# A change to a kernel

A Trainium2 kernel in Tile for eight cores. Each change is traced through the code before it is run; then its result is given, and at the end why.

## The inputs

From the reference program:

~~~python
D_MODEL = 1024
BATCH = 1
SEQ = 1024
DEPTH = 2
GRID_W = 64
CTX_LEN = 256
N_MIXERS = 4
ATT_HEADS = 8
ATT_DK = 64
ATT_DV = 2 * ATT_DK
ATT_QK_WIDTH = ATT_HEADS * 2 * ATT_DK
ATT_WIDTH = ATT_HEADS * ATT_DV
Q_BLOCK = 128
ROPE_BASE = 10000.0
CONF_WIDTH = D_MODEL
CONF_KW = 31
SC_WIDTH = D_MODEL
SC_KW = 3
POOL_WIDTH = D_MODEL
POOL_WINDOWS = (2, 4, 8, 16)
POOL_GROUP = POOL_WIDTH // len(POOL_WINDOWS)
DEEPNORM_ALPHA = (2 * DEPTH) ** 0.25
DEEPNORM_BETA = (8 * DEPTH) ** -0.25
LN_EPS = 1e-5
kernel_name = "hybrid_interleaved_diffusion_block"
_drawn_inputs = setup_float32
def setup_float32(seed: int = 0) -> dict:
    key = jax.random.key(0)
    ks = iter(jax.random.split(key, 64))
    nrm = lambda shape, s: jax.random.normal(next(ks), shape, jnp.float32) * s
    nA, nB, nC, nD = (_layers_of_kind(k) for k in range(N_MIXERS))
    D = D_MODEL
    return {
        "x": nrm((BATCH, SEQ, D), 1.0),
        "c": nrm((BATCH, D), 1.0),
        "ctx": nrm((BATCH, CTX_LEN, D), 1.0),
        "c_ctx": nrm((D,), 1.0),
        "mod_w": nrm((DEPTH, D, 3 * D), D ** -0.5),
        "mod_b": nrm((DEPTH, 3 * D), 0.02),
        "ln_g": 1.0 + nrm((DEPTH, D), 0.05),
        "ln_b": nrm((DEPTH, D), 0.02),
        "attn_w_in": nrm((nA, D, 2 * ATT_QK_WIDTH + 2 * ATT_WIDTH), D ** -0.5),
        "attn_w_out": nrm((nA, ATT_WIDTH, D), ATT_WIDTH ** -0.5 * DEEPNORM_BETA),
        "attn_lambda_q1": nrm((nA, ATT_DK), 0.1),
        "attn_lambda_k1": nrm((nA, ATT_DK), 0.1),
        "attn_lambda_q2": nrm((nA, ATT_DK), 0.1),
        "attn_lambda_k2": nrm((nA, ATT_DK), 0.1),
        "attn_subln_g": 1.0 + nrm((nA, ATT_DV), 0.05),
        "conf_w_in": nrm((nB, D, 3 * CONF_WIDTH), D ** -0.5),
        "conf_dw_w": nrm((nB, CONF_KW, CONF_WIDTH), CONF_KW ** -0.5),
        "conf_dw_b": nrm((nB, CONF_WIDTH), 0.02),
        "conf_ln_g": 1.0 + nrm((nB, CONF_WIDTH), 0.05),
        "conf_ln_b": nrm((nB, CONF_WIDTH), 0.02),
        "conf_w_out": nrm((nB, CONF_WIDTH, D), CONF_WIDTH ** -0.5 * DEEPNORM_BETA),
        "sc_w_in": nrm((nC, D, 4 * SC_WIDTH), D ** -0.5),
        "sc_conv_w": nrm((nC, SC_KW, SC_WIDTH), SC_KW ** -0.5),
        "sc_w_out": nrm((nC, SC_WIDTH, D), SC_WIDTH ** -0.5 * DEEPNORM_BETA),
        "pool_w_in": nrm((nD, D, 2 * POOL_WIDTH), D ** -0.5),
        "pool_w_group": nrm((nD, len(POOL_WINDOWS), POOL_GROUP, POOL_GROUP), POOL_GROUP ** -0.5),
        "pool_scale": 1.0 + nrm((nD, POOL_WIDTH), 0.1),
        "pool_w_out": nrm((nD, POOL_WIDTH, D), POOL_WIDTH ** -0.5 * DEEPNORM_BETA),
    }
def setup_float32(seed=0):
    import zlib
    import numpy as np
    out = dict(_drawn_inputs(seed))
    spreads = {}
    factors = {'mod_b': 5.643,
     'attn_lambda_q1': 200.0,
     'attn_lambda_q2': 45.952,
     'attn_lambda_k2': 23.464,
     'attn_subln_g': 8.0,
     'conf_dw_b': 8.0,
     'conf_ln_g': 8.0,
     'conf_ln_b': 29.984}
    for name, (base, spread) in spreads.items():
        noise = np.random.default_rng([zlib.crc32(name.encode()), seed]).standard_normal(out[name].shape)
        drawn = base * np.exp(spread * noise) if base else spread * noise
        out[name] = __import__('jax').numpy.asarray(drawn.astype(out[name].dtype))
    for name, factor in factors.items():
        out[name] = (out[name] * factor).astype(out[name].dtype)
    return out
def setup_inputs():
    return {k: jnp.asarray(v).astype(jnp.bfloat16) for k, v in setup_float32(0).items()}
~~~

## The kernel

This version passes the check below. Parts that the changes do not touch are left out, as marked.

~~~python
import math
import numpy as np
import ml_dtypes
import concourse.bass as bass
from concourse import mybir
from concourse.masks import make_identity
from concourse.libnrt import logical_to_physical_core_id, get_dma_mask_from_physical
BF = mybir.dt.bfloat16
F32 = mybir.dt.float32
AF = mybir.ActivationFunctionType
OP = mybir.AluOpType
AX = mybir.AxisListType
# ... lines 13 to 15 left out
EPS = 1e-5
# ... lines 17 to 52 left out
def kernel(tc, ins, outs):
    nc = tc.nc
    out = outs[0]
    pid = nc.partition_id()
# ... lines 57 to 60 left out
    with tc.sbuf_pool(name="sb", bufs=1) as sb, tc.sbuf_pool(name="wk", bufs=2) as wk, \
            tc.psum_pool(name="ps", bufs=1) as pp, \
            tc.manual_schedule(engines={mybir.EngineType.PE, mybir.EngineType.DVE, mybir.EngineType.Activation}):
        def S(shape, dt, name, tag=None):
            return sb.tile(shape, dt, name=name, tag=tag or name)
        def big():
            return pp.tile([128, 1024], F32, name="big", tag="big", bufs=2)
        def av(name):
            return pp.tile([128, 512], F32, name=name, tag="av", bufs=3)
        pre = [True]
        def misc(shape, dt):
            if pre[0]:
                return pp.tile(shape, dt, name="avm", tag="av", bufs=3)
            return pp.tile(shape, dt, name="misc", tag="misc", bufs=1)
        ld = nc.sync.dma_start
# ... lines 76 to 83 left out
        ld(out=xo[:], in_=ins["x"][0])
        nc.scalar.dma_start(out=ccol[:, 0:1], in_=ins["c"].rearrange("o p -> p o"))
        ld(out=ccol[:, 1:2], in_=ins["c_ctx"].rearrange("(p o) -> p o", o=1))
        nc.scalar.dma_start(out=mw0[:], in_=ins["mod_w"][0, :, 0:2048])
        ld(out=co[:], in_=ins["ctx"][0])
        ld(out=mbr[:], in_=ins["mod_b"].rearrange("l (i p) -> (l i) p", p=128))
        wact = S([1, 1], F32, "wact")
        nc.scalar.activation(wact[:], warm[0:1, 0:1], AF.Tanh)
        ident_t = S([128, 128], BF, "ident")
        make_identity(nc, ident_t[:])
        ident = ident_t[:]
# ... lines 95 to 99 left out
        def fill(n):
            fp_ = pp.tile([128, 512], F32, name="fill", tag="misc", bufs=1)
            for _ in range(n):
                nc.tensor.matmul(fp_[:], lhsT=warm[:, 0:128], rhs=warm[:], start=True, stop=True)
        fill(5)
        def fill_big(n):
            fp_ = big()
# ... lines 107 to 113 stand in the diff
        e4 = cb[:, 128:160]
        msk = cb[0:32, 160:164]
        sel = cb[0:32, 164:172]
        mm = nc.tensor.matmul
        negh = S([128, 1], F32, "negh")
        nc.gpsimd.memset(negh[:], -0.5)
        inv = S([128, 1], BF, "inv")
        nc.gpsimd.memset(inv[:], 1.0 / 1024)
        def tr(o, i, idn):
            mm(o, lhsT=i, rhs=idn, start=True, stop=True, is_transpose=True)
        xT = S([128, 8, 128], BF, "xT")
        cxT = S([128, 8, 32], BF, "cxT")
        def xtr(j):
            tps = pp.tile([128, 2, 128], BF, name="tps", tag="av", bufs=3)
            for i in range(2):
                k = 2 * j + i
                tr(tps[:, i, :], xo[:, 128 * k:128 * k + 128], ident)
            nc.vector.tensor_copy(xT[:, 2 * j:2 * j + 2, :], tps[:])
# ... lines 132 to 137 left out
        nc.vector.scalar_tensor_tensor(csl[:], cth[:], 1.0, chf[:], op0=OP.add, op1=OP.mult)
# ... lines 139 to 141 left out
        def modpart(n, mw, mps, w):
            for i in range(n):
                last = mm(mps[:, i * w:i * w + w], lhsT=mw[:, 128 * i:128 * i + 128], rhs=csl[:, 0:w], start=(i == 0), stop=True,
# ... lines 145 to 149 left out
        fill(1)
# ... lines 151 to 154 left out
        cps_ = pp.tile([128, 8, 32], BF, name="ctps", tag="av", bufs=3)
        for k in range(8):
            tr(cps_[:, k, :], co[:, 128 * k:128 * k + 128], ident[0:32, 0:32])
        nc.vector.tensor_copy(cxT[:], cps_[:])
        mbp = misc([128, 48], BF)
        tr(mbp[:], mbr[:], ident[0:48, 0:48])
# ... lines 161 to 164 left out
        fill(7)
        mcp0 = S([128, 8, 32], F32, "mcp0")
        with tc.collective(replica_groups=G, shared_outs=[xal[:], cal[:], mcp0[:]], sems=6) as cc:
            def agx(j):
                return cc.remote_dma_broadcast_einops(xall[j], xT[:, 2 * j:2 * j + 2, :], remote_sem=cc.sems[j],
# ... lines 170 to 172 left out
            n1, n2, n3 = agx(1), agx(2), agx(3)
            n4 = cc.remote_dma_broadcast_einops(cal[:], cxT[:], remote_sem=cc.sems[5], repeat="R p k f -> S p R k f")
            cc.wait_inc(cc.sems[0], n0, acquire=[xall[0]])
            fence0 = cc.wait_inc(cc.sems[4], nr, acquire=[mcp0[:]])
            cc.wait_inc(cc.sems[1], n1, acquire=[xall[1]])
            cc.wait_inc(cc.sems[2], n2, acquire=[xall[2]])
            cc.wait_inc(cc.sems[3], n3, acquire=[xall[3]])
            fence1 = cc.wait_inc(cc.sems[5], n4, acquire=[cal[:]])
        def after(inst, fence):
            tc.add_manual_dep(inst.ins, fence.ins.name, mybir.DependencyInfo(mybir.DependencyClass.Sync, mybir.DependencyReason.DATA))
        def ldl(fence, **kw):
            after(nc.sync.dma_start(**kw), fence)
        cos = S([128, 1024], BF, "cos")
        sin = S([128, 1024], BF, "sin")
        ldl(colev, out=wa[1][:], in_=wi[:, :, bass.ds(pid * 128 + 1024, 128)])
        ldl(colev, out=cb[:], in_=d_cb[:])
        ldl(colev, out=cos[:], in_=d_cos[:])
        ldl(colev, out=sin[:], in_=d_sin[:])
# ... lines 191 to 199 stand in the diff
        wci = ins["conf_w_in"][0].rearrange("(k p) n -> p k n", p=128)
        wc = [S([128, 3072], BF, f"wc{k}") for k in range(8)]
        vrow = S([33, 128], BF, "vrow")
        wcr = S([32, 128], BF, "wcr")
        ldl(fence0, out=vrow[0:8, :], in_=ins["conf_ln_g"].rearrange("o (k p) -> (o k) p", p=128))
        ldl(fence0, out=vrow[8:16, :], in_=ins["conf_ln_b"].rearrange("o (k p) -> (o k) p", p=128))
        ldl(fence0, out=vrow[16:24, :], in_=ins["ln_g"][0:1].rearrange("o (k p) -> (o k) p", p=128))
        ldl(fence0, out=vrow[24:32, :], in_=ins["ln_b"][0:1].rearrange("o (k p) -> (o k) p", p=128))
# ... lines 208 to 213 stand in the diff
            nc.vector.tensor_reduce(dst, src, axis=AX.X, op=OP.add)
            nc.vector.tensor_add(dst, dst, bias)
        def misc1(shape, dt):
            return pp.tile(shape, dt, name="misc", tag="misc", bufs=1)
        def gate_diag(l, g):
            gc = S([128, 8], F32, f"gatec{l}")
            nc.vector.tensor_scalar_mul(gc[:], g, 1.0 / ALPHA)
            gd = S([128, 8, 128], BF, f"gated{l}", "gated")
            for k in range(8):
                nc.vector.tensor_scalar_mul(gd[:, k, :], ident, gc[:, k:k + 1])
            W["gd", l] = gd
            W["gr", l] = S([128, 1024], BF, f"gater{l}", "gater")
        def gate_mm(l, h):
            ps = misc1([128, 512], F32)
            mm(ps[:], lhsT=onesb, rhs=W["gd", l][:, 4 * h:4 * h + 4, :].rearrange("p a b -> p (a b)"), start=True, stop=True)
            W["gps", l, h] = ps
        def gate_ev(l, h):
            nc.vector.tensor_copy(W["gr", l][:, 512 * h:512 * h + 512], W["gps", l, h][:])
        mc0 = S([128, 16, 2], F32, "mc0")
        modsum(mc0[:], mcp0[:].rearrange("p r (i w) -> p i w r", w=2), mbc[:, 0:16].unsqueeze(2).to_broadcast([128, 16, 2]))
        hx = [S([128, 1024], BF, f"hx{k}") for k in range(8)]
        hc = [S([128, 256], BF, f"hc{k}") for k in range(8)]
        qT = S([128, 1024], BF, "qT")
        kT = S([128, 1280], BF, "kT")
        qk0 = [big(), big()]
        qk1 = [av("qps1"), av("kps1")]
        def mod_x(k):
            xa = xall[k // 2]
            nc.vector.tensor_scalar(hx[k][:].rearrange("p (r f) -> p r f", r=8), xa[:, :, k % 2, 0:128],
                                    mc0[:, 8 + k, 0:1], mc0[:, k, 0:1], op0=OP.mult, op1=OP.add)
        def mod_c(k):
            nc.vector.tensor_scalar(hc[k][:].rearrange("p (r f) -> p r f", r=8), cal[:, :, k, :],
                                    mc0[:, 8 + k, 1:2], mc0[:, k, 1:2], op0=OP.mult, op1=OP.add)
        def proj(dst, w, h, kk):
            for k in kk:
                mm(dst[:, 0:512], lhsT=wa[w][:, k, :], rhs=hx[k][:, 512 * h:512 * h + 512], start=(k == 0), stop=(k == 7))
        qb = {}
        def evac(which, c, n=512):
            if (which, c // 512) not in qb:
                qb[which, c // 512] = tuple(wk.tile([128, 512], BF, name=nm, bufs=4) for nm in ("qb", "t1", "t2"))
            o = c % 512
            nc.scalar.copy(qb[which, c // 512][0][:, o:o + n], (qk0, qk1)[c // 512][which][:, o:o + n])
        def rope_cos(which, c, n=512, e=None):
            t, t1, _ = qb[which, c // 512]
            o = c % 512
            (e or nc.vector).tensor_tensor(out=t1[:, o:o + n], in0=t[:, o:o + n], in1=cos[:, c:c + n], op=OP.mult)
        def rope_mm(which, c, ps, n=512):
            o = c % 512
            mm(ps, lhsT=rm, rhs=qb[which, c // 512][0][:, o:o + n], start=True, stop=True)
            qb["ps", which, c] = ps
        def rope_sin(which, c, n=512):
            o = c % 512
            nc.vector.tensor_mul(qb[which, c // 512][2][:, o:o + n], qb["ps", which, c], sin[:, c:c + n])
# ... lines 267 to 290 left out
        rope_add(1, 0, 256)
        proj(qk1[1], 1, 1, (2,))
        rope_mm(1, 256, av("rk0")[:, 0:256], 256)
        rope_cos(1, 256, 256)
        rope_sin(1, 256, 256)
        rope_add(1, 256, 256)
        proj(qk1[1], 1, 1, (3,))
# ... lines 298 to 329 stand in the diff
        def rsqrt_(dst, var, eps):
            n = dst.shape[1]
            ve = wk.tile([128, 4], F32, name="ve")
            nc.vector.tensor_scalar_add(ve[:, 0:n], var, eps)
            nc.gpsimd.tensor_tensor(out=dst, in0=ve[:, 0:n], in1=negh[:].to_broadcast([128, n]), op=OP.pow)
        def fold_sg():
            sgc = S([128, 1], F32, "sgc")
            nc.vector.tensor_scalar_mul(sgc[:], sg[:], 0.8)
            nc.vector.tensor_scalar_mul(W["gr", 0][:], W["gr", 0][:], sgc[:])
        def prep_lambda():
            lpf = S([64, 2], F32, "lpf")
            nc.vector.tensor_mul(lpf[:, 0:1], lq[:, 0:1], lq[:, 1:2])
            nc.vector.tensor_mul(lpf[:, 1:2], lq[:, 2:3], lq[:, 3:4])
            W["lpf"] = lpf
        def lambda_exp(lps):
            le = S([128, 2], F32, "le")
            nc.scalar.activation(le[:], lps, AF.Exp)
            nlam = S([128, 1], F32, "nlam")
            nc.vector.scalar_tensor_tensor(nlam[:], le[:, 1:2], -0.2, le[:, 0:1], op0=OP.add, op1=OP.subtract)
            W["nlam"] = nlam
        def prep_vec():
            vps = pp.tile([128, 2048], BF, name="vps", tag="big", bufs=2)[:, 0:33]
            tr(vps, vrow[:], ident[0:33, 0:33])
            vcol = S([128, 33], F32, "vcol")
            nc.vector.tensor_copy(vcol[:], vps)
            W["vcol"] = vcol
        def prep_mod1():
            mc1 = S([128, 24], F32, "mc1")
            modsum(mc1[:], mcp1[:].rearrange("p r i -> p i r"), mbc[:, 24:48])
            vcol = W["vcol"]
            acol = S([128, 8], F32, "acol")
            bcol = S([128, 8], F32, "bcol")
# ... lines 362 to 364 left out
            W["acol"], W["bcol"] = acol, bcol
            gate_diag(1, mc1[:, 16:24])
        def prep_conv():
            wrep = S([32, 4, 4, 32], BF, "wrep")
            nc.vector.tensor_tensor(out=wrep[:], in0=wcr[:].rearrange("p (g c) -> p g c", g=4).unsqueeze(2).to_broadcast([32, 4, 4, 32]),
                                    in1=msk.unsqueeze(1).unsqueeze(3).to_broadcast([32, 4, 4, 32]), op=OP.mult)
            W["wrep"] = wrep
        def prep_conv2():
            wrep = W["wrep"]
            wps = big()[:, 0:32]
            for g in range(4):
                mm(wps[:, 8 * g:8 * g + 8], lhsT=wrep[:, g].rearrange("p s c -> p (s c)"), rhs=sel, start=True, stop=True)
# ... lines 377 to 379 left out
            nc.gpsimd.tensor_tensor(out=w4[:], in0=wcol[:].unsqueeze(2).to_broadcast([128, 32, 32]),
                                    in1=e4.unsqueeze(1).to_broadcast([128, 32, 32]), op=OP.mult)
            W["w4"] = w4
        def gfold(l, key, ks, e=nc.vector):
            def f():
                w = wo if l == 0 else W["wco"]
                for k in ks:
                    e.tensor_tensor(out=w[:, k, :], in0=w[:, k, :], in1=W["gr", l][:], op=OP.mult)
            return f
        def kctx():
            kcps = av("kc")[:, 0:256]
            for k in range(8):
                mm(kcps, lhsT=wa[1][:, k, :], rhs=hc[k][:], start=(k == 0), stop=(k == 7))
            nc.vector.tensor_copy(kT[:, 1024:1280], kcps)
        wo = S([128, 8, 1024], BF, "wo")
        def gate0_part():
            gmp = misc1([128, 10], F32)
            modpart(8, mwg, gmp, 1)
            mm(gmp[:, 8:10], lhsT=onesf[0:64, :], rhs=W["lpf"][:], start=False, stop=True, skip_group_check=True)
            colg = S([128, 10], F32, "mcolg")
            nc.vector.tensor_copy(colg[:], gmp[:])
            W["colg"] = colg
            gcp = S([128, 8, 8], F32, "gcp")
            W["gcp"] = gcp
            with tc.collective(replica_groups=G, shared_outs=[gcp[:]], sems=1) as cc:
                n = cc.remote_dma_broadcast_einops(gcp[:], colg[:, 0:8], remote_sem=cc.sems[0], repeat="R p f -> S p R f")
                fence2 = cc.wait_inc(cc.sems[0], n, acquire=[gcp[:]])
# ... lines 407 to 414 stand in the diff
            gate_diag(0, g0[:])
# ... lines 416 to 425 stand in the diff
        accs = {}
        def score(s):
            qh, kt = s // 10, s % 10
            sp = big()
            ks = slice(128 * kt, 128 * kt + 128)
            for m in range(2):
                hp = slice(64 * m, 64 * m + 64)
                mm(sp[:, 512 * m:512 * m + 512], lhsT=kT[hp, ks], rhs=qT[hp, 512 * qh:512 * qh + 512], start=True, stop=True)
            p = wk.tile([128, 1024], BF, name="pexp", bufs=4)[:] if s % 12 < 4 else px[:, s % 12 - 4, :]
            nc.scalar.activation(p, sp[:], AF.Exp, scale=0.125)
            pts[s] = p
# ... lines 437 to 440 left out
        def attend(s):
            qh, kt = s // 10, s % 10
            if kt == 0:
                accs[qh] = [av(f"acc{b}") for b in range(3)]
            p = pts[s]
            for i in range(8):
                c0 = 512 * (i % 2) + 128 * (i // 2)
                mm(slot(accs[qh], i), lhsT=p[:, c0:c0 + 128], rhs=vts[kt][:], start=(kt == 0 and i in (0, 1, 6)),
                   stop=(kt == 9), skip_group_check=True)
        def NB(b):
            return 3 if b < 2 else 2
        def view(acc, b):
            return acc[b][:, 0:129 * NB(b)].rearrange("p (a c) -> p a c", c=129)
        lm = S([128, 8], F32, "lm")
# ... lines 455 to 461 stand in the diff
        def lam_mix(i, a, b):
            t0 = wk.tile([128, 128], F32, name="t0", bufs=4)
            lc = 8 * (i // 4) + i % 4
            nc.scalar.activation(t0[:], a, AF.Copy, scale=lrs[:, lc:lc + 1])
            nc.vector.scalar_tensor_tensor(oo_[:, i, :], b, lm[:, i:i + 1], t0[:], op0=OP.mult, op1=OP.add)
        def combine0():
# ... lines 468 to 471 left out
            nc.vector.tensor_scalar_mul(lm[:, 0:4], lr[:, 4:8], W["nlam"][:])
            for i in range(4):
                lam_mix(i, slot(accs[0], 2 * i)[:, 0:128], slot(accs[0], 2 * i + 1)[:, 0:128])
        def sumsq(i, act=False):
            o = oo_[:, i, :]
            jk = wk.tile([128, 128], F32, name="jk")
            if act:
# ... lines 479 to 497 stand in the diff
                    c0 = 512 * m + 128 * i
                    mm(t[:, 129 * m:129 * m + 129], lhsT=pts[10 + kt][:, c0:c0 + 128], rhs=vts[kt][:],
                       start=(kt == 0 and m == 0), stop=(kt == 9), skip_group_check=True)
        def pair_row(i):
            t = accs[1, i]
            lr2 = lrs[:, 8:16].rearrange("p (m q) -> p m q", m=2)
            nc.vector.reciprocal(lr2[:, :, i], t[:, 0:258].rearrange("p (a c) -> p a c", c=129)[:, :, 128])
            nc.vector.tensor_scalar_mul(lm[:, 4 + i:5 + i], lrs[:, 12 + i:13 + i], W["nlam"][:])
        def pair_mix(i):
            t = accs[1, i]
            lam_mix(4 + i, t[:, 0:128], t[:, 129:257])
            sumsq(4 + i)
            rsqrt_(rs[:, 4 + i:5 + i], ss[:, 4 + i:5 + i], EPS)
        def safe_attention():
            qz = S([128, 2, 128], BF, "qz", "jk0")
            nc.vector.memset(qz[:], 0.0)
            with tc.For_i(0, 8) as qt:
                for m in range(2):
                    hp = slice(64 * m, 64 * m + 64)
                    nc.vector.tensor_copy(qz[hp, m, :], qT[hp, bass.ds(qt * 128, 128)])
                ls = wk.tile([128, 4], F32, name="ls")
                mx = wk.tile([128, 4], F32, name="mxs")
                acc = av("sacc")
                for m in range(2):
                    sa, sc = big(), big()
                    q = qz[:, m, :]
                    mm(sa[:, 0:512], lhsT=q, rhs=kT[:, 0:512], start=True, stop=True)
                    mm(sa[:, 512:1024], lhsT=q, rhs=kT[:, 512:1024], start=True, stop=True)
                    mm(sc[:, 0:256], lhsT=q, rhs=kT[:, 1024:1280], start=True, stop=True)
                    nc.vector.tensor_reduce(mx[:, 0:1], sa[:], axis=AX.X, op=OP.max)
                    nc.vector.tensor_reduce(mx[:, 1:2], sc[:, 0:256], axis=AX.X, op=OP.max)
                    nc.vector.tensor_tensor(out=mx[:, 2:3], in0=mx[:, 0:1], in1=mx[:, 1:2], op=OP.max)
                    nc.vector.tensor_scalar_mul(mx[:, 3:4], mx[:, 2:3], -0.125)
                    pa = wk.tile([128, 1024], BF, name="pa", tag="pexp", bufs=4)
                    pb = wk.tile([128, 1024], BF, name="pb", tag="pexp", bufs=4)
                    nc.scalar.activation(pa[:], sa[:], AF.Exp, scale=0.125, bias=mx[:, 3:4])
                    nc.scalar.activation(pb[:, 0:256], sc[:, 0:256], AF.Exp, scale=0.125, bias=mx[:, 3:4])
                    for k2 in range(5):
                        tpp = misc([128, 2, 128], BF)
                        for i in range(2):
                            kt = 2 * k2 + i
                            tr(tpp[:, i, :], pa[:, 128 * kt:128 * kt + 128] if kt < 8 else pb[:, 128 * (kt - 8):128 * (kt - 8) + 128], ident)
                        pT = wk.tile([128, 2, 128], BF, name="pT", tag="t1", bufs=4)
                        nc.vector.tensor_copy(pT[:], tpp[:])
                        for i in range(2):
                            mm(acc[:, 256 * m:256 * m + 129], lhsT=pT[:, i, :], rhs=vts[2 * k2 + i][:],
                               start=(k2 == 0 and i == 0), stop=(k2 == 4 and i == 1))
                    nc.vector.reciprocal(ls[:, m:m + 1], acc[:, 256 * m + 128:256 * m + 129])
                nc.vector.tensor_mul(ls[:, 2:3], ls[:, 1:2], W["nlam"][:])
                t0 = wk.tile([128, 128], F32, name="st0", tag="t0", bufs=4)
                nc.vector.tensor_scalar_mul(t0[:], acc[:, 0:128], ls[:, 0:1])
                oo = wk.tile([128, 128], F32, name="so", tag="t0", bufs=4)
                nc.vector.scalar_tensor_tensor(oo[:], acc[:, 256:384], ls[:, 2:3], t0[:], op0=OP.mult, op1=OP.add)
                jk = wk.tile([128, 128], F32, name="sjk", tag="jk")
# ... lines 552 to 564 stand in the diff
        proj(qk1[1], 1, 1, range(4, 8))
        for k in range(1, 8):
# ... lines 567 to 612 stand in the diff
        gate_ev(0, 0)
        score(16)
        score(17)
        attend(6)
        gate_mm(0, 1)
        attend(7)
        gate_ev(0, 1)
# ... lines 620 to 698 stand in the diff
            n1 = cc.remote_dma_broadcast_einops(mcp1[:], col1[:], remote_sem=cc.sems[1], repeat="R p f -> S p R f")
            fence3 = cc.wait_inc(cc.sems[0], n, acquire=[yA[:]])
# ... lines 701 to 710 stand in the diff
        g1r = S([128, 1024], BF, "ln_g1", "cos")
        b1r = S([128, 1024], BF, "ln_b1", "sin")
        ldl(fence3, out=g1r[:], in_=ins["ln_g"][1].partition_broadcast(128))
        ldl(fence3, out=b1r[:], in_=ins["ln_b"][1].partition_broadcast(128))
        GR = ((0, 512), (512, 384), (896, 128))
        xps = [av(f"xp{g}") for g in range(3)]
        for ps, (c0, n) in zip(xps, GR):
            mm(ps[:, 0:n], lhsT=ident, rhs=xo[:, c0:c0 + n], start=True, stop=False)
        prep_conv2()
# ... lines 720 to 726 stand in the diff
        nc.vector.memset(u4[:, :, 0:16], 0.0)
        nc.vector.memset(u4[:, :, 1036:1056], 0.0)
# ... lines 729 to 735 stand in the diff
        for h in range(2):
            mm(W["gps1"][h], lhsT=onesb, rhs=W["gd", 1][:, 4 * h:4 * h + 4, :].rearrange("p a b -> p (a b)"),
               start=True, stop=True)
        fill(4)
        mv0 = S([128, 2], F32, "mv0")
        nc.vector.bn_aggr(mv0[:], st0[:])
        nmu0 = S([128, 1], F32, "nmu0")
        rst0 = S([128, 1], F32, "rst0")
        rsqrt_(rst0[:], mv0[:, 1:2], EPS / (ALPHA * ALPHA))
# ... lines 745 to 747 left out
        nc.vector.tensor_scalar(xc[1][:, 0:384], xps[1][:, 0:384], mv0[:, 0:1], None, op0=OP.subtract)
        nc.scalar.activation(xc[1][:, 384:512], xps[2][:, 0:128], AF.Identity, bias=nmu0[:])
        dg0 = S([128, 128], BF, "dg0")
        nc.vector.tensor_scalar_mul(dg0[:], ident, rst0[:])
        h1 = [S([128, 128], BF, f"h1_{k}") for k in range(8)]
        tbm = misc1([128, 512], F32)
        tb = {0: tps2[0][:, 0:128], 1: tps2[0][:, 128:256], 2: tbm[:, 0:128], 3: tbm[:, 128:256],
              6: tbm[:, 256:384], 7: tbm[:, 384:512], 4: xps[2][:, 0:128], 5: xps[2][:, 128:256]}
        for k in tb:
            mm(tb[k], lhsT=xc[k // 4][:, 128 * (k % 4):128 * (k % 4) + 128],
               rhs=dg0[:], start=(k in (0, 2, 4)), stop=True, skip_group_check=True)
        for k in range(8):
            if (k // 2) % 2:
                nc.scalar.activation(h1[k][:], tb[k], AF.Identity, scale=acol[:, k:k + 1], bias=bcol[:, k:k + 1])
            else:
                nc.vector.tensor_scalar(h1[k][:], tb[k], acol[:, k:k + 1], bcol[:, k:k + 1], op0=OP.mult, op1=OP.add)
        for h in range(2):
            nc.vector.tensor_copy(W["gr", 1][:, 512 * h:512 * h + 512], W["gps1"][h])
# ... lines 766 to 768 left out
        nc.gpsimd.tensor_tensor(out=x1[:], in0=x1[:], in1=g0r[:], op=OP.mult)
        nc.gpsimd.tensor_tensor(out=x1[:], in0=x1[:], in1=b0r[:], op=OP.add)
        uT = S([128, 8, 128], BF, "uT", "hx2")
        for j in range(2):
            gg = av("gg")
            gas = (av("ga0"), av("ga1"))
            for dst, base, ii in ((gg, 1024, (0, 1, 2, 3)), (gas[0], 0, (0, 1)), (gas[1], 0, (2, 3))):
                for k in range(8):
                    for i in ii:
                        c0 = base + 128 * (4 * j + i)
                        mm(dst[:, 128 * (i - ii[0]):128 * (i - ii[0]) + 128], lhsT=wc[k][:, c0:c0 + 128], rhs=h1[k][:],
# ... lines 780 to 782 left out
            for e in range(2):
                nc.vector.scalar_tensor_tensor(uT[:, 4 * j + 2 * e:4 * j + 2 * e + 2, :].rearrange("p a b -> p (a b)"),
                                               th[:, 256 * e:256 * e + 256], 1.0, gas[e][:, 0:256], op0=OP.add, op1=OP.mult)
# ... lines 786 to 792 left out
        gfold(1, 1, range(8))()
        zs = S([128, 8, 128], BF, "zs", "hx3")
        for j in range(2):
            gg = av("zz")
            for i in range(4):
                c0 = 2048 + 128 * (4 * j + i)
                for k in range(8):
                    mm(gg[:, 128 * i:128 * i + 128], lhsT=wc[k][:, c0:c0 + 128], rhs=h1[k][:], start=(k == 0), stop=(k == 7))
            nc.scalar.activation(zs[:, 4 * j:4 * j + 4, :].rearrange("p a b -> p (a b)"), gg[:], AF.Silu)
        cv = S([128, 8, 128], BF, "cv", "hx4")
        sq = S([128, 8, 128], BF, "sq", "hx6")
        stp = misc1([128, 8, 2], F32)
        def stats(hs):
            for k in range(hs.start, hs.stop):
                for a, src in enumerate((cv, sq)):
                    mm(stp[:, k, a:a + 1], lhsT=src[:, k, :], rhs=inv[:], start=(k == 0 and a == 0), stop=True,
                       skip_group_check=True)
        prev = None
        for t0_, n in ((0, 512), (512, 384), (896, 128)):
            cps = av("conv")
            for j in range(8):
                for g in range(4):
                    mm(cps[32 * g:32 * g + 32, 0:n], lhsT=w4[:, 8 * g + j, :], rhs=u4[:, g, t0_ + 4 * j:t0_ + 4 * j + n],
                       start=(j == 0), stop=(j == 7), tile_position=(0, 32 * g), skip_group_check=True)
            if prev is not None and prev.start == 0:
# ... lines 818 to 836 left out
        nc.vector.tensor_reduce(me[:], sta[:].rearrange("p r a -> p a r"), axis=AX.X, op=OP.add)
        meb = S([128, 1], BF, "meb")
        nc.scalar.copy(meb[:], me[:, 0:1])
        nm2 = S([128, 1], F32, "nm2")
        nc.vector.scalar_tensor_tensor(nm2[:], me[:, 0:1], -1.0, me[:, 0:1], op0=OP.mult, op1=OP.mult)
        va = S([128, 1], F32, "va")
        nc.vector.scalar_tensor_tensor(va[:], me[:, 1:2], EPS, nm2[:], op0=OP.add, op1=OP.add)
        rst = S([128, 1], BF, "rst")
        nc.gpsimd.tensor_tensor(out=rst[:], in0=va[:], in1=negh[:], op=OP.pow)
# ... lines 846 to 853 stand in the diff
        for ps, (c0, n) in zip(fps, GR):
            mm(ps[:, 0:n], lhsT=ident, rhs=x1[:, c0:c0 + n], start=True, stop=False)
        parts = (0, 1, 2, 4, 6, 8)
        bc = [t[:].unsqueeze(1) for t in bst]
        def sub_(a, b):
            nc.vector.tensor_sub(n1[:, a:b, :], ct[:, a:b, :], bc[0].to_broadcast([128, b - a, 128]))
        def mul_(a, b):
            nc.vector.tensor_mul(n1[:, a:b, :], n1[:, a:b, :], bc[1].to_broadcast([128, b - a, 128]))
            for k in range(a, b):
                nc.scalar.activation(thv[:, k, :], n1[:, k, :], AF.Silu, scale=vcol[:, k:k + 1], bias=vcol[:, 8 + k:9 + k])
        def gate_(a, b):
            nc.vector.tensor_mul(y2[:, a:b, :], thv[:, a:b, :], zs[:, a:b, :])
        sub_(0, 2)
        sub_(2, 4)
        mm(bps[1][:, 0:128], lhsT=rst[:].to_broadcast([128, 128]), rhs=ident, start=True, stop=True)
        nc.scalar.copy(bst[1][:], bps[1][:, 0:128])
        fill(4)
# ... lines 871 to 881 left out
        for kk in ((0,), (1,), (2, 3), (4, 5, 6, 7)):
            for ps, (c0, n) in zip(fps, GR):
                for k in kk:
                    mm(ps[:, 0:n], lhsT=y2[:, k, :], rhs=wco[:, k, c0:c0 + n], start=False, stop=(k == 7))
        st1 = S([128, 3, 6], F32, "st1")
        for g, (ps, (c0, n)) in enumerate(zip(fps, GR)):
            nc.vector.bn_stats(st1[:, g, :], ps[:, 0:n])
# ... lines 889 to 891 left out
        rsqrt_(rst1[:], mv1[:, 1:2], EPS / (ALPHA * ALPHA))
# ... lines 893 to 897 left out
        nc.vector.scalar_tensor_tensor(tf[:], fps[0][:], mv1[:, 0:1], g1r[:, 0:512], op0=OP.subtract, op1=OP.mult)
        nc.scalar.activation(xh[:, 0:384], fps[1][:, 0:384], AF.Identity, bias=nmu1[:])
        nc.scalar.activation(xh[:, 384:512], fps[2][:, 0:128], AF.Identity, bias=nmu1[:])
        for q in range(2):
            cs = slice(256 * q, 256 * q + 256)
            nc.scalar.activation(xh[:, cs], xh[:, cs], AF.Copy, scale=rst1[:])
            nc.vector.scalar_tensor_tensor(xf[:, cs], tf[:, cs], rst1[:], b1r[:, cs], op0=OP.mult, op1=OP.add)
# ... lines 905 to 911 left out
        with tc.collective(replica_groups=G, shared_outs=[wo[:]], sems=NP) as cc:
            for arm in tc.SwitchCoreId([mybir.EngineType.Pool], n=128):
# ... lines 914 to 917 left out
                if me_ == 0:
                    cc.wait_entry_barrier(synchronizes=[wo[:]])
                    tot = sum(bin(get_dma_mask_from_physical(logical_to_physical_core_id(base + r), ph)).count("1")
                              for r in range(1, 8))
                    for i in range(NP):
                        cc.wait_inc(cc.sems[i], tot, acquire=[wo[:, :, CW * i:CW * i + CW]])
                else:
                    for i in range(NP):
                        cs = slice(CW * i, CW * i + CW)
                        cc.remote_dma(wo[:, me_, cs], xf[:, cs], remote_sem=cc.sems[i], pid=ph % 8,
                                      routing_id=arm.pa.rid, dma_engine_mask=msk_)
        for c0, n in ((0, 256), (256, 256), (512, 512)):
            nc.scalar.dma_start(out=out[0, 0:128, c0:c0 + n], in_=xf[:, c0:c0 + n])
        for i in range(NP):
            cs = slice(CW * i, CW * i + CW)
            nc.sync.dma_start(out=out[0, 128:1024, cs].rearrange("(r p) f -> p r f", p=128), in_=wo[:, 1:8, cs])
~~~

## The check

Each version is built for the chip and then run in the instruction-level simulator with its race detector on. The run must end, and the outputs must be finite and agree with the reference within bounds. A version can fail by a data race, a semaphore race, a deadlock, NaN or inf, wrong values, a read of memory that it has not written, or a refusal by the build. The simulator fills memory that was never written with NaN and refuses most reads of bytes that still belong to an earlier tile. Tile gives a tile its slot at its first write; tiles of one tag take their slots in the order in which the code first writes them, while other ready work may be reordered; a deadlock over slots is found when the kernel is built.

## Change 1, to the kernel above

~~~diff
--- before.py
+++ after.py
@@ -107,7 +107,7 @@
             for _ in range(n):
                 nc.tensor.matmul(fp_[:, 0:512], lhsT=warm[:, 0:128], rhs=warm[:], start=True, stop=True)
         wi = ins["attn_w_in"][0].rearrange("(k p) n -> p k n", p=128)
-        wvz = S([128, 8, 256], BF, "wvz")
+        wv = S([128, 8, 128], BF, "wv")
         wa = [S([128, 8, 128], BF, f"wa{j}") for j in range(2)]
         ld(out=wa[0][:], in_=wi[:, :, bass.ds(pid * 128, 128)])
         rm = cb[:, 0:128]
@@ -191,9 +191,8 @@
         mwg = S([128, 1024], BF, "mwg", "mw")
         lq = S([64, 4], BF, "lq")
         sg = S([128, 1], BF, "sg")
-        ldl(fence0, out=wvz[:, :, 0:128], in_=wi[:, :, bass.ds(pid * 128 + 2048, 128)])
+        ldl(fence0, out=wv[:], in_=wi[:, :, bass.ds(pid * 128 + 2048, 128)])
         ldl(fence0, out=mwg[:], in_=ins["mod_w"][0, :, 2048:3072])
-        ldl(fence0, out=wvz[:, :, 128:256], in_=wi[:, :, bass.ds(pid * 128 + 3072, 128)])
         for j, n in enumerate(["attn_lambda_q1", "attn_lambda_k1", "attn_lambda_q2", "attn_lambda_k2"]):
             ldl(fence0, out=lq[:, j:j + 1], in_=ins[n].rearrange("o p -> p o"))
         ldl(fence0, out=sg[:], in_=ins["attn_subln_g"].rearrange("o p -> p o"))
@@ -208,6 +207,8 @@
         ldl(fence0, out=vrow[32:33, :], in_=ins["conf_dw_b"][:])
         nc.vector.memset(wcr[:], 0.0)
         ldl(fence0, out=wcr[0:31, :], in_=ins["conf_dw_w"][0])
+        for k in range(2):
+            ldl(fence0, out=wc[k][:], in_=wci[:, k, :])
         W = {}
         rowb = [S([128, 1024], BF, f"{nm}0") for nm in ("ln_g", "ln_b")]
         def modsum(dst, src, bias):
@@ -298,32 +299,32 @@
         vts = [S([128, 129], BF, f"vt{t}") for t in range(10)]
         for t in range(10):
             nc.gpsimd.memset(vts[t][:, 128:129], 1.0)
-        gz = S([128, 8, 128], F32, "gz")
         def pv_mm(t, ps):
             for k in range(8):
-                mm(ps, lhsT=hx[k][:, 128 * t:128 * t + 128], rhs=wvz[:, k, 0:128], start=(k == 0), stop=(k == 7))
+                mm(ps, lhsT=hx[k][:, 128 * t:128 * t + 128], rhs=wv[:, k, :], start=(k == 0), stop=(k == 7))
             W["pv", t] = ps
         def pv_ev(t):
             nc.vector.tensor_copy(vts[t][:, 0:128], W["pv", t])
         def pv(t, ps=None):
             pv_mm(t, misc1([128, 128], F32)[:] if ps is None else ps)
             pv_ev(t)
-        def pz_mm(t, ps):
-            for i in range(2):
+        hxo = S([128, 8, 128], BF, "hxo")
+        def mod_own(ks):
+            for k in ks:
+                nc.vector.tensor_scalar(hxo[:, k, :], xT[:, k, :], mc0[:, 8 + k, 0:1], mc0[:, k, 0:1], op0=OP.mult, op1=OP.add)
+        zs1 = S([128, 8, 128], BF, "zs1")
+        def z_mm(h0, ps):
+            for h in range(4):
                 for k in range(8):
-                    mm(ps[:, i, :], lhsT=hx[k][:, 128 * (t + i):128 * (t + i) + 128], rhs=wvz[:, k, 128:256],
+                    mm(ps[:, 128 * h:128 * h + 128], lhsT=W["wz", k][:, 128 * (h0 + h):128 * (h0 + h) + 128], rhs=hxo[:, k, :],
                        start=(k == 0), stop=(k == 7))
-        def pz_gz(t, ps):
-            nc.scalar.activation(gz[:, t:t + 2, :], ps, AF.Silu)
-        def pz(t, ps=None):
-            ps = misc1([128, 2, 128], F32)[:] if ps is None else ps
-            pz_mm(t, ps)
-            pz_gz(t, ps)
+        def z_ev(h0, ps):
+            nc.scalar.activation(zs1[:, h0:h0 + 4, :].rearrange("p a b -> p (a b)"), ps, AF.Silu)
         def vctx():
             ps = misc1([128, 256], F32)
             for i in range(2):
                 for k in range(8):
-                    mm(ps[:, 128 * i:128 * i + 128], lhsT=hc[k][:, 128 * i:128 * i + 128], rhs=wvz[:, k, 0:128],
+                    mm(ps[:, 128 * i:128 * i + 128], lhsT=hc[k][:, 128 * i:128 * i + 128], rhs=wv[:, k, :],
                        start=(k == 0), stop=(k == 7))
             for i in range(2):
                 nc.vector.tensor_copy(vts[8 + i][:, 0:128], ps[:, 128 * i:128 * i + 128])
@@ -407,8 +408,13 @@
             ldl(fence2, out=wo[:], in_=ins["attn_w_out"][0].rearrange("(k p) n -> p k n", p=128))
             mw1 = W["mw1"] = S([128, 3072], BF, "mw1", "mw")
             ldl(fence2, out=mw1[:], in_=ins["mod_w"][1])
-            for k in range(6):
-                ldl(fence2, out=wc[k][:], in_=wci[:, k, :])
+            ldl(fence2, out=wc[2][:], in_=wci[:, 2, :])
+        def load_wz():
+            for k in range(8):
+                w = W["wz", k] = S([128, 1024], BF, f"wz{k}", f"hx{k}")
+                ld(out=w[:], in_=wi[:, k, 3072:4096])
+            for k in range(3, 5):
+                ld(out=wc[k][:], in_=wci[:, k, :])
         def gate0_sum():
             g0 = S([128, 8], F32, "g0")
             modsum(g0[:], W["gcp"][:].rearrange("p r i -> p i r"), mbc[:, 16:24])
@@ -416,10 +422,9 @@
         pre[0] = False
         yT = S([128, 8, 128], BF, "yT")
         lrs = S([128, 16], F32, "lrs")
-        og = S([128, 8, 128], BF, "og")
         rs = S([128, 8], F32, "rs")
         dg = S([128, 8, 128], BF, "dg")
-        oo_ = S([128, 8, 128], F32, "oo")
+        oo_ = S([128, 8, 128], BF, "oo")
         ss = S([128, 8], F32, "ss")
         px = S([128, 8, 1024], BF, "px", "xal")
         pts = {}
@@ -455,7 +460,7 @@
         def diag_dg(i):
             nc.vector.tensor_scalar_mul(dg[:, i, :], ident, rs[:, i:i + 1])
         def diag_t(i, ps):
-            mm(ps, lhsT=og[:, i, :], rhs=dg[:, i, :], start=True, stop=True)
+            mm(ps, lhsT=oo_[:, i, :], rhs=dg[:, i, :], start=True, stop=True)
         def load_silu():
             t = wk.tile([1, 1], F32, name="wact2")
             nc.scalar.activation(t[:], warm[0:1, 0:1], AF.Silu)
@@ -479,19 +484,14 @@
                 nc.scalar.activation(jk[:], o, AF.Square, scale=1.0 / math.sqrt(128.0), accum_out=ss[:, i:i + 1])
             else:
                 nc.vector.scalar_tensor_tensor(jk[:], o, 1.0 / 128, o, op0=OP.mult, op1=OP.mult, accum_out=ss[:, i:i + 1])
-        def gated(i, e):
-            e.tensor_tensor(out=og[:, i, :], in0=oo_[:, i, :], in1=gz[:, i, :], op=OP.mult)
-        def post0g():
-            for i in range(4):
-                gated(i, nc.gpsimd)
         def post0c_mm():
             W["pt"] = misc1([128, 512], F32)
             for i in range(4):
                 diag_t(i, W["pt"][:, 128 * i:128 * i + 128])
         def post0c_ev():
-            nc.vector.tensor_copy(yT[:, 0:4, :].rearrange("p a b -> p (a b)"), W["pt"][:])
+            nc.scalar.copy(yT[:, 0:4, :].rearrange("p a b -> p (a b)"), W["pt"][:])
         def pair_av(i):
-            t = av(f"accp{i}")[:] if i < 3 else big()[:, 0:512]
+            t = av(f"accp{i}")[:] if i > 1 else big()[:, 0:512]
             accs[1, i] = t
             for kt in range(10):
                 for m in range(2):
@@ -552,13 +552,12 @@
                 nc.vector.scalar_tensor_tensor(jk[:], oo[:], 1.0 / 128, oo[:], op0=OP.mult, op1=OP.mult, accum_out=ls[:, 3:4])
                 rr = wk.tile([128, 4], F32, name="srs")
                 rsqrt_(rr[:, 0:1], ls[:, 3:4], EPS)
-                nc.vector.scalar_tensor_tensor(og[:, bass.ds(qt, 1), :].rearrange("p a b -> p (a b)"), oo[:], rr[:, 0:1],
-                                               gz[:, bass.ds(qt, 1), :].rearrange("p a b -> p (a b)"), op0=OP.mult, op1=OP.mult)
+                nc.vector.tensor_scalar_mul(oo_[:, bass.ds(qt, 1), :].rearrange("p a b -> p (a b)"), oo[:], rr[:, 0:1])
             for i in (6, 7):
                 nc.vector.tensor_copy(dg[:, i, :], ident)
             tp = misc([128, 6, 128], BF)
             for i in range(6):
-                tr(tp[:, i, :], og[:, i, :], ident)
+                tr(tp[:, i, :], oo_[:, i, :], ident)
             nc.vector.tensor_copy(yT[:, 0:6, :], tp[:])
         score(0)
         score(1)
@@ -567,46 +566,48 @@
             mod_c(k)
         prep_lambda()
         evac(1, 512)
+        score(2)
+        score(3)
         pv_mm(0, misc1([128, 128], F32)[:])
         rope_mm(1, 512, av("rk1")[:])
         rope_cos(1, 512, e=nc.gpsimd)
         pv_ev(0)
-        score(2)
-        score(3)
         pv_mm(1, misc1([128, 128], F32)[:])
         rope_sin(1, 512)
         rope_add(1, 512)
         pv_ev(1)
+        score(4)
+        score(5)
         kctx()
         gate0_part()
-        score(4)
-        score(5)
-        pv(2)
-        pv(3, av("pv3")[:, 0:128])
         rope_mm(0, 512, av("rq1")[:])
         rope_sin(0, 512)
         rope_add(0, 512)
         score(6)
         score(7)
+        pv(2)
+        pv(3, av("pv3")[:, 0:128])
+        score(8)
+        score(9)
         pv(4)
         attend(0)
         prep_conv()
-        score(8)
-        score(9)
-        pv(5)
         lambda_exp(W["colg"][:, 8:10])
-        attend(1)
         score(10)
         score(11)
+        pv(5)
+        attend(1)
+        mod_own(range(4))
+        score(12)
+        score(13)
         pv(6)
         gate0_sum()
         attend(2)
-        score(12)
-        score(13)
-        pv(7)
         attend(3)
         score(14)
         score(15)
+        pv(7)
+        load_wz()
         attend(4)
         gate_mm(0, 0)
         attend(5)
@@ -620,79 +621,69 @@
         fold_sg()
         score(18)
         score(19)
+        load_silu()
         vctx()
+        mod_own(range(4, 8))
         gfold(0, 0, (0,))()
-        load_silu()
         gfold(0, 0, (1,))()
         gfold(0, 0, (3,), nc.gpsimd)()
         gfold(0, 0, (4,), nc.gpsimd)()
+        pair_av(0)
         attend(8)
-        gfold(0, 0, (2,))()
         attend(9)
         combine0()
-        pz(0)
         for i in range(4):
             sumsq(i, True)
-        rsqrt_(rs[:, 0:4], ss[:, 0:4], EPS)
-        pz(2, big()[:, 0:256].rearrange("p (a b) -> p a b", a=2))
-        post0g()
-        pair_av(0)
+        pair_av(1)
         prep_vec()
         pair_row(0)
-        for i in range(4):
+        pair_mix(0)
+        rsqrt_(rs[:, 0:4], ss[:, 0:4], EPS)
+        pair_row(1)
+        pair_mix(1)
+        for i in range(5):
             diag_dg(i)
-        pair_mix(0)
+        pair_av(2)
         post0c_mm()
-        pair_av(1)
-        pair_row(1)
         post0c_ev()
-        pair_mix(1)
-        pair_av(2)
         pair_row(2)
         pair_mix(2)
-        diag_dg(4)
         pair_av(3)
-        zp = big()
+        zp = (av("zp0"), big())
         pair_row(3)
         diag_dg(5)
         inr = S([128, 16], F32, "inr")
         nc.vector.tensor_scalar(inr[:], lrs[:], LR_HI, None, op0=OP.is_lt)
         cnt = S([128, 1], F32, "cnt")
         nc.vector.scalar_tensor_tensor(inr[:], lrs[:], LR_LO, inr[:], op0=OP.is_gt, op1=OP.mult, accum_out=cnt[:])
-        pz4 = misc1([128, 2, 128], F32)
-        pz_mm(4, pz4)
-        gps = zp[0:1, 512:513]
+        pair_mix(3)
+        z_mm(0, zp[0])
+        gps = zp[1][0:1, 512:513]
         mm(gps, lhsT=cnt[:], rhs=onesf[:, 0:1], start=True, stop=True)
-        pz6 = zp[:, 0:256].rearrange("p (a b) -> p a b", a=2)
-        pz_mm(6, pz6)
-        pair_mix(3)
-        pz_gz(4, pz4[:])
         flag = S([1, 1], mybir.dt.int32, "flag")
         nc.scalar.copy(flag[:], gps)
-        pz_gz(6, pz6)
-        gated(4, nc.vector)
-        gated(5, nc.vector)
-        diag_dg(6)
         ta = misc1([128, 256], F32)
         for i in (4, 5):
             diag_t(i, ta[:, 128 * (i - 4):128 * (i - 4) + 128])
-        gated(6, nc.vector)
-        gated(7, nc.vector)
+        diag_dg(6)
+        nc.scalar.copy(yT[:, 4:6, :].rearrange("p a b -> p (a b)"), ta[:])
+        z_ev(0, zp[0][:])
         diag_dg(7)
-        nc.vector.tensor_copy(yT[:, 4:6, :].rearrange("p a b -> p (a b)"), ta[:])
         fv = nc.values_load(flag[0:1, 0:1], min_val=0, max_val=NSUM)
         with tc.If(fv < NSUM):
             safe_attention()
-        tb_ = av("tb")
+        tb_ = misc1([128, 256], F32)
         for i in (6, 7):
             diag_t(i, tb_[:, 128 * (i - 6):128 * (i - 6) + 128])
-        nc.vector.tensor_copy(yT[:, 6:8, :].rearrange("p a b -> p (a b)"), tb_[:, 0:256])
-        m1p = misc1([128, 24], F32)
+        nc.vector.tensor_copy(yT[:, 6:8, :].rearrange("p a b -> p (a b)"), tb_[:])
+        m1p = big()[:, 0:24]
         modpart(24, W["mw1"], m1p, 1)
         col1 = S([128, 24], F32, "mcol1")
-        nc.vector.tensor_copy(col1[:], m1p[:])
+        nc.vector.tensor_copy(col1[:], m1p)
         mcp1 = S([128, 8, 24], F32, "mcp1")
         load_silu()
+        z_mm(4, zp[1][:, 0:512])
+        z_ev(4, zp[1][:, 0:512])
         yA = S([128, 8, 128], BF, "yA", "xT")
         with tc.collective(replica_groups=G, shared_outs=[yA[:], mcp1[:]], sems=2) as cc:
             n = cc.remote_dma_broadcast_einops(yA[:], yT[:], remote_sem=cc.sems[0], rearrange="R p S f -> S p R f")
@@ -701,10 +692,10 @@
             cc.wait_inc(cc.sems[1], n1, acquire=[mcp1[:]])
         u4 = S([128, 4, 1056], BF, "u4", "mw")
         g0r, b0r = rowb
+        for k in (5, 6, 7):
+            ldl(fence3, out=wc[k][:], in_=wci[:, k, :])
         for t, nm in zip(rowb, ("ln_g", "ln_b")):
             ldl(fence3, out=t[:], in_=ins[nm][0].partition_broadcast(128))
-        for k in (6, 7):
-            ldl(fence3, out=wc[k][:], in_=wci[:, k, :])
         wco = S([128, 8, 1024], BF, "wco", "xal")
         ldl(fence3, out=wco[:], in_=ins["conf_w_out"][0].rearrange("(k p) n -> p k n", p=128))
         W["wco"] = wco
@@ -720,7 +711,10 @@
         gfold(0, 0, (5,))()
         gfold(0, 0, (6,))()
         gfold(0, 0, (7,))()
-        fill(4)
+        yz = S([128, 8, 128], BF, "yz")
+        for k in (0, 2, 4, 6):
+            nc.vector.tensor_mul(yz[:, k:k + 2, :], yA[:, k:k + 2, :], zs1[:, k:k + 2, :])
+        fill(2)
         prep_mod1()
         acol, bcol = W["acol"], W["bcol"]
         vcol, w4 = W["vcol"], W["w4"]
@@ -729,7 +723,7 @@
         st0 = S([128, 3, 6], F32, "st0")
         for g, (ps, (c0, n)) in enumerate(zip(xps, GR)):
             for k in range(8):
-                mm(ps[:, 0:n], lhsT=yA[:, k, :], rhs=wo[:, k, c0:c0 + n], start=False, stop=(k == 7))
+                mm(ps[:, 0:n], lhsT=yz[:, k, :], rhs=wo[:, k, c0:c0 + n], start=False, stop=(k == 7))
             nc.vector.bn_stats(st0[:, g, :], ps[:, 0:n])
         tps2 = [big(), big()]
         W["gps1"] = tps2[1][:, 0:512], tps2[1][:, 512:1024]
@@ -846,8 +840,8 @@
         bps = [misc1([128, 128], F32), big()]
         bst = [S([128, 128], BF, f"bst{a}") for a in range(2)]
         y2 = S([128, 8, 128], BF, "y2", "hx7")
-        n1 = S([128, 8, 128], BF, "n1", "wvz")
-        thv = S([128, 8, 128], BF, "thv", "gz")
+        n1 = S([128, 8, 128], BF, "n1", "wv")
+        thv = S([128, 8, 128], BF, "thv")
         fps = [av(f"fp{g}") for g in range(3)]
         mm(bps[0][:], lhsT=meb[:].to_broadcast([128, 128]), rhs=ident, start=True, stop=True)
         nc.scalar.copy(bst[0][:], bps[0][:])
~~~

### Trace

1. The diff, in order.
- `wvz` [128,8,256] becomes `wv` [128,8,128]; the z half of its load goes.
- `wc[0]`, `wc[1]` are loaded behind `fence0`.
- `gz` and the `pz` helpers go. `hxo`, `zs1`, `mod_own`, `z_mm` and `z_ev` arrive.
- `wc[2]` stays behind `fence2`. `load_wz` writes eight `wz{k}` under tags `hx{k}`, then `wc[3]`, `wc[4]`.
- `og` goes; `oo_` becomes BF and feeds `diag_t`.
- `gated` goes; `post0c_ev` moves to ScalarE; `pair_av` takes `big()` for i = 0, 1 and `av` for i = 2, 3.
- `safe_attention` writes `oo_`.
- The score, pv and attend calls are reordered. `pair_av(0)` moves before `attend(8)`, `pair_av(1)` before `prep_vec()`. `zp` becomes an av and a big; `tb_` goes to misc, `m1p` to big.
- `wc[5..7]` move to `fence3`; `yz` is new; `n1` takes tag "wv", `thv` its own tag.

2. Space. Removed: `wvz` 4096 to 2048 (-2048), `gz` -4096, `og` -2048, `oo_` -2048. Added: `hxo`, `zs1`, `yz`, `thv`, 2048 each. The net is -2048 bytes per partition. Nothing grows.

3. Are the `hx{k}` slots free for `wz{k}`? The printed readers of `hx` are `proj` and `pv_mm`; the last is `pv(7)`, directly before `load_wz()`. `vctx` and `kctx` read `hc`. Sizes agree: 1024 BF each. The printed later tenants `uT` (hx2), `zs` (hx3), `cv` (hx4), `sq` (hx6) and `y2` (hx7) come after `z_mm(4, ...)`, the last reader of `wz`. This closes.

4. `xT` shares its tag with `yA`. `mod_own(range(4, 8))` reads `xT` after `vctx()`, well before the collective names `yA` in `shared_outs`. `hxo` k = 0..3 is written before `score(12)`, k = 4..7 after `vctx()`, and `z_mm(0, ...)` reads all eight later. Each byte has a writer.

5. Does z still line up with y? `zs1[p, h, t]` comes from columns 3072 + 128h + p over this core's own 128 tokens. `yA` arrives by "R p S f -> S p R f", so `yA[p, R, f]` holds head R for own token f. `yz` multiplies like with like in four pairs, k = 0, 2, 4, 6, covering 0..7. The gate now follows the row normalisation of `oo_` alone; previously `sumsq` also ran on `oo_` before gating. The algebra is unchanged.

6. `pexp` slots (4) and `px` rows. Score 12 reuses score 0's slot, and `attend(0)` precedes it. Score 13 needs `attend(1)`, also earlier. Scores 14 and 15 need `attend(2)` and `attend(3)`, both earlier. Score 16 rewrites `px[0]` after `attend(4)`; score 19 rewrites `px[3]` after `attend(7)`. `score(4)` follows `rope_add(1, 512)`, `score(8)` follows `kctx()`, and `score(10)` follows `rope_add(0, 512)`. This closes.

7. The av slots (3). `accs[0]` holds all three from `attend(0)` to `combine0()`. `rq1` and `pv3` are read before `attend(0)`. `pair_av(2)` comes after `combine0()`. No conflict is found here.

8. The big slots (2), from `score(18)` on. `score(18)` and `score(19)` take both, and each frees its slot at its Exp. `pair_av(0)`: `t = av(f"accp{i}")[:] if i > 1 else big()[:, 0:512]`, so i = 0 takes big slot A. `attend(8)` and `attend(9)` write av banks. `pair_av(1)` takes slot B. Both are now occupied.

9. Next in code comes `prep_vec()`: `vps = pp.tile([128, 2048], BF, name="vps", tag="big", bufs=2)[:, 0:33]`, then `tr(vps, ...)`. That is 4096 bytes, one full big slot, and its first write needs A or B. Who frees A? The readers of `accs[1, 0]` are `pair_row(0)` (`nc.vector.reciprocal(lr2[:, :, i], ...)`) and `pair_mix(0)`, both after `prep_vec()`. B's readers, `pair_row(1)` and `pair_mix(1)`, come later still.

10. Could VectorE run `pair_row(0)` first? The kernel opens `tc.manual_schedule(engines={... PE, ... DVE, ... Activation})`, so those three keep code order. `prep_vec` itself ends in `nc.vector.tensor_copy(vcol[:], vps)`, which stands before `pair_row(0)` on VectorE. The Trainium skill's PSUM page states that VectorE's queue is strict FIFO. The circle: the transpose into `vps` waits for slot A; A waits for `pair_row(0)` on VectorE; that stands behind the `vcol` copy; the copy waits for the transpose. ScalarE's part of `pair_mix(0)` cannot help, since VectorE is also a reader of the tile.

11. Was this closed before the change? The old `pair_av(0)` took an av slot, and the old `pz(2, big()...)` was evacuated by its own Silu straight away, so `prep_vec` found a free big. The change of the condition to `i > 1`, together with `pair_av(1)` moving ahead of `prep_vec()`, removes that.

12. The next big user. `zp = (av("zp0"), big())`: `gps` is written in `zp[1]`, and `z_mm(4, zp[1][:, 0:512])` and `z_ev(4, ...)` come after the `tc.If`. Inside the If, `safe_attention` does `sa, sc = big(), big()`. With `zp[1]` held across the If, one slot is left. `sa` takes it and `sc` needs another. `sa` is released by its Exp, whose bias `mx[:, 3:4]` depends on the reduction over `sc`. That is a second circle: the tiles are placed at build even if the branch is not taken. The old `zp` was last read by `pz_gz(6, pz6)`, before the If.

13. Remaining places. `ta` and `tb_` share the single misc slot, but `ta` is read by the ScalarE copy before the If. The misc tile in `safe_attention` is read by its copies before `tb_` is written. `m1p` in big is read by the `col1` copy. The bf16 `oo_` operands are legal for ScalarE and VectorE; `accum_out` goes to the F32 `ss`. `nc.scalar.copy` from PSUM into BF SBUF is legal. `n1` under "wv" follows `vctx`, the last reader of `wv`.

14. Weighing. Data placement, values and space close. The cycle at `prep_vec()` is fixed by code order on PE and VectorE and holds on every schedule; the one at `safe_attention` comes later. Both concern the two big PSUM slots, so the forecast is that the build finds a slot deadlock, first at `vps`. The remaining doubt is only whether the manual engines could be ordered otherwise.

Verdict before the run: it deadlocks (chance of passing: 4 in 100).

### Result

The version deadlocked.

~~~text
concourse.bass_interp.DeadlockException: Deadlock detected!
Tile vps_851 (needed by I-852, InstMatmult from kernel.py::123) is waiting for a slot of tag 'big' of pool 'ps' (bufs=2); all of that tag's slots are held by big_769, big_830.
If the tiles on a line above must be live at the same time, raise bufs= for their tag or give some of them another tag.
Core 0, ins I-854, InstTensorCopy from kernel.py::355 deadlocked waiting for instruction I-852, InstMatmult from kernel.py::123 to complete in instruction I-854
Core 0, ins I-855, InstReciprocal from kernel.py::504 deadlocked waiting for instruction I-854, InstTensorCopy from kernel.py::355 to start in instruction I-855
Core 0, ins I-856, InstTensorScalarPtr from kernel.py::505 deadlocked waiting for instruction I-855, InstReciprocal from kernel.py::504 to complete in instruction I-856
Core 0, ins I-858, InstActivation from kernel.py::470 deadlocked waiting for instruction I-855, InstReciprocal from kernel.py::504 to complete in instruction I-858
Core 0, ins I-859, InstTensorScalarPtr from kernel.py::471 deadlocked waiting for instruction I-856, InstTensorScalarPtr from kernel.py::505 to complete in instruction I-859
Core 0, ins I-859, InstTensorScalarPtr from kernel.py::471 deadlocked waiting for instruction I-858, InstActivation from kernel.py::470 to complete in instruction I-859
Core 0, ins I-859, InstTensorScalarPtr from kernel.py::471 deadlocked waiting for instruction I-855, InstReciprocal from kernel.py::504 to start in instruction I-859
Core 0, ins I-861, InstTensorScalarPtr from kernel.py::486 deadlocked waiting for instruction I-859, InstTensorScalarPtr from kernel.py::471 to complete in instruction I-861
Core 0, ins I-863, InstTensorScalarPtr from kernel.py::334 deadlocked waiting for instruction I-861, InstTensorScalarPtr from kernel.py::486 to complete in instruction I-863
Core 0, ins I-864, InstTensorTensor from kernels/tile_own_fbf
~~~

## Trying a fix

Steps 8 to 10 found it: `vps_851` waits for tag 'big' while `big_769` and `big_830` are the tiles of `pair_av(0)` and `pair_av(1)`. I-854 is the `vcol` copy, and I-855 the reciprocal of `pair_row(0)` behind it. Step 12's `zp[1]` needs mending too.

~~~diff
--- before.py
+++ after.py
@@ -636,5 +636,4 @@
             sumsq(i, True)
         pair_av(1)
-        prep_vec()
         pair_row(0)
         pair_mix(0)
@@ -645,4 +644,5 @@
             diag_dg(i)
         pair_av(2)
+        prep_vec()
         post0c_mm()
         post0c_ev()
@@ -683,6 +683,7 @@
         mcp1 = S([128, 8, 24], F32, "mcp1")
         load_silu()
-        z_mm(4, zp[1][:, 0:512])
-        z_ev(4, zp[1][:, 0:512])
+        zq = big()
+        z_mm(4, zq[:, 0:512])
+        z_ev(4, zq[:, 0:512])
         yA = S([128, 8, 128], BF, "yA", "xT")
         with tc.collective(replica_groups=G, shared_outs=[yA[:], mcp1[:]], sems=2) as cc:
~~~

All readers of both pair tiles now stand before `prep_vec()`, so `vps` finds a slot. `zp[1]` ends at the `flag` copy, which leaves both big slots to `sa` and `sc`; `zq` is first written after the If. No SBUF tile is added, and `vcol` still precedes `prep_mod1`. Remaining risks are the bf16 `oo_` against the bounds and a fault resting on a left-out line, both judged small. Chance of passing: 86 in 100.

The patched version gave wrong values.

~~~text
AssertionError: relative error 3.106551e-01 > 2e-2
assert 0.3106551441144534 < 0.02
~~~

### A second try, on top of the first

The slot deadlock is gone; a second fault that it hid now shows: relative error 3.106551e-01 against 2e-2. `gfold(0, 0, ...)` multiplies one block of `wo` by `W["gr", 0]`, which holds layer 0's gate and, through `fold_sg`, 0.8 times the subln gain. The `xps` matmuls read `wo[:, k]` for all eight k. The failing version folds 0, 1, 3, 4 before the attention ends and 5, 6, 7 before `prep_mod1()`: seven blocks. Change 1 deleted `gfold(0, 0, (2,))()` between `attend(8)` and `attend(9)` and added it nowhere, so head 2 enters the sum without gate and gain. A repair must fold block 2 once, after `fold_sg()` and before the `xps` matmuls. Its old place supplies that. Recounts of `pv`, `mod_own`, `diag_dg`, the pairs and the `wc` loads find none missing.

~~~diff
--- before.py
+++ after.py
@@ -631,4 +631,5 @@
         pair_av(0)
         attend(8)
+        gfold(0, 0, (2,))()
         attend(9)
         combine0()
~~~

With the line back, every k from 0 to 7 is folded exactly once, after `fold_sg()` and before the matmuls that read `wo`. The fold takes no slot and no space; on VectorE it stands before `combine0()` and waits only for `wo` and `W["gr", 0]`, as its neighbours do. One unscaled head of eight suits the size of the error. The remaining risk is bf16 rounding in `oo_`, or another error of value masked by this one. Chance of passing: 93 in 100.

The patched version passed the check.

The run confirms the two tries together: with `wo`'s block 2 folded, the values agree with the reference. It was a simulator run, not a run on a chip. The patch cures the fault. It gives up the transpose's early place before `pair_row(0)` and one tile shared by `gps` and `z_mm(4, ...)`. No run tested the `zq` hunk alone, so step 12's circle is not proven.

## Why change 1 failed

A tile gets its slot at its first write, and when all slots of its tag are held, that write waits until the uses of one of the tiles that hold them are done. `tc.manual_schedule` keeps those readers in code order. Before the change `pair_av(0)` used an `av` tile, `pair_av(1)` came after `prep_vec()`, and the big of `pz(2, ...)` was freed by its Silu.

The second rule is one of values: each block of `wo` must be folded once before the matmuls that read it. Nothing in the build enforces it, since an unfolded block is written and finite; only the comparison with the reference shows it. Before the change, the call between `attend(8)` and `attend(9)` supplied block 2.

On a chip. The build stops while the instructions are being ordered, so no program exists and nothing reaches a chip.

The trace in hindsight. Steps 9 and 10 decided the deadlock. The message prints their links from the held slots through the transpose and the `vcol` copy to `pair_row(0)`; that the reads of `pair_row(0)` and `pair_mix(0)` release the slot is read from the code.

Step 14's "Data placement, values and space close" is false for values. Change 1 deletes `gfold(0, 0, (2,))()`, and no step mentions the deletion. Step 1's "`wc[5..7]` move to `fence3`" is true of `wc[5]` alone: `wc[6]` and `wc[7]` were already loaded behind `fence3`. The first try left it out as well and ended with wrong values; the patched version adds the call back and passes.

Step 12's second circle was never reached in a run. In the patched version `zp[1]` is last read before the If, by the `flag` copy, and `zq` is first written after it.

The slot, tag and byte counts of steps 2, 6 and 8 hold on recount.

To carry over. When a change moves accumulators into another PSUM tag or earlier in the code, list the tiles of that tag live at each later first write. Where they fill the tag's slots, check that the releasing reads of at least one of them do not stand behind that write, or behind an instruction that waits for it, on an engine kept in code order. When calls are reordered, count the removed ones against the added ones, as with `gfold` for k = 2.
